# Reordering the first FFN input groups: split accumulation for groups 0 and 1 with partial sums kept in SBUF, groups 2 and 3 computed in between

A Trainium2 kernel in Tile, reviewed for correctness before it was run.

## The reference

~~~python
import math
import jax, jax.numpy as jnp
from jax import lax
import numpy as np
D_MODEL = 2048
BATCH = 1
SEQ = 256
DEPTH = 1
D_MIX = D_MODEL
D_MLSTM = D_MIX // 2
D_HGRN = D_MIX - D_MLSTM
M_HEADS = 4
M_DV = D_MLSTM // M_HEADS
M_DQK = M_DV // 2
H_HEADS = 8
H_DH = D_HGRN // H_HEADS
CONV_W = 4
CHUNK = 64
D_FF = int(math.ceil(8 * D_MODEL / 3 / 256)) * 256
N_MOD = 6
EPS = 1e-5
DEEPNORM_ALPHA = (2 * DEPTH) ** 0.25
DEEPNORM_BETA = (8 * DEPTH) ** -0.25
IN_COLS = (2 * M_HEADS * M_DQK,
           D_MLSTM,
           D_MLSTM,
           M_HEADS,
           M_HEADS,
           D_HGRN,
           D_HGRN,
           D_HGRN,
           D_HGRN)
D_IN = sum(IN_COLS)
SPLIT_IDX = tuple(int(s) for s in np.cumsum(IN_COLS)[:-1])
kernel_name = "hymba_mlstm_hgrn2_deepnorm_adaln"
def layer_norm(x, g, b):
    xf = x.astype(jnp.float32)
    mu = xf.mean(-1, keepdims=True)
    var = jnp.square(xf - mu).mean(-1, keepdims=True)
    return ((xf - mu) * lax.rsqrt(var + EPS)).astype(x.dtype) * g + b
def head_norm(h, w, center):
    hf = h.astype(jnp.float32)
    if center:
        hf = hf - hf.mean(-1, keepdims=True)
    hf = hf * lax.rsqrt(jnp.square(hf).mean(-1, keepdims=True) + EPS)
    return hf.reshape(h.shape[0], h.shape[1], -1) * w
def causal_dwconv(x, w, b):
    T = x.shape[1]
    xp = jnp.pad(x, ((0, 0), (CONV_W - 1, 0), (0, 0)))
    return sum(w[j] * xp[:, j:j + T] for j in range(CONV_W)) + b
def to_chunks(a):
    B, T = a.shape[:2]
    a = a.reshape((B, T // CHUNK, CHUNK) + a.shape[2:])
    return jnp.moveaxis(a, (1, 3), (0, 2))
def from_chunks(a):
    a = jnp.moveaxis(a, (0, 2), (1, 3))
    return a.reshape((a.shape[0], -1) + a.shape[3:])
def mlstm_chunkwise(q, k, v, ig, fg):
    f32 = jnp.float32
    B, T, H, dk = q.shape
    dv = v.shape[-1]
    q = q.astype(f32) * dk ** -0.5
    k = k.astype(f32)
    v = v.astype(f32)
    log_f = jax.nn.log_sigmoid(fg.astype(f32))
    ig = ig.astype(f32)
    causal = jnp.tril(jnp.ones((CHUNK, CHUNK), dtype=bool))
    def step(carry, xs):
        C_prev, n_prev, m_prev = carry
        qc, kc, vc, ic, lfc = xs
        b = jnp.cumsum(lfc, axis=-1)
        logD = jnp.where(causal, b[..., :, None] - b[..., None, :] + ic[..., None, :], -jnp.inf)
        m_inter = b + m_prev[..., None]
        m_t = jnp.maximum(m_inter, logD.max(-1))
        Dw = jnp.exp(logD - m_t[..., None])
        w_inter = jnp.exp(m_inter - m_t)
        S = jnp.einsum('bhtd,bhsd->bhts', qc, kc) * Dw
        num = jnp.einsum('bhts,bhsv->bhtv', S, vc) + w_inter[..., None] * jnp.einsum('bhtd,bhdv->bhtv', qc, C_prev)
        den = S.sum(-1) + w_inter * jnp.einsum('bhtd,bhd->bht', qc, n_prev)
        h = num / jnp.maximum(jnp.abs(den), jnp.exp(-m_t))[..., None]
        b_last = b[..., -1]
        log_w_end = b_last[..., None] - b + ic
        m_new = jnp.maximum(b_last + m_prev, log_w_end.max(-1))
        w_end = jnp.exp(log_w_end - m_new[..., None])
        decay = jnp.exp(b_last + m_prev - m_new)
        C_new = decay[..., None, None] * C_prev + jnp.einsum('bhs,bhsd,bhsv->bhdv', w_end, kc, vc)
        n_new = decay[..., None] * n_prev + jnp.einsum('bhs,bhsd->bhd', w_end, kc)
        return (C_new, n_new, m_new), h
    init = (jnp.zeros((B, H, dk, dv), f32), jnp.zeros((B, H, dk), f32), jnp.zeros((B, H), f32))
    xs = (to_chunks(q), to_chunks(k), to_chunks(v), to_chunks(ig), to_chunks(log_f))
    _, hs = lax.scan(step, init, xs)
    return from_chunks(hs)
def hgrn2_chunkwise(q, f_pre, i, lb):
    f32 = jnp.float32
    B, T, H, dh = q.shape
    q = jax.nn.silu(q.astype(f32))
    f_pre = f_pre.astype(f32)
    log_f = jnp.logaddexp(jnp.log(lb), jnp.log1p(-lb) + jax.nn.log_sigmoid(f_pre))
    k = (1.0 - lb) * jax.nn.sigmoid(-f_pre)
    v = i.astype(f32)
    causal = jnp.tril(jnp.ones((CHUNK, CHUNK), dtype=bool))[:, :, None]
    def step(S_prev, xs):
        qc, kc, vc, lfc = xs
        b = jnp.cumsum(lfc, axis=2)
        rel = jnp.where(causal, b[:, :, :, None, :] - b[:, :, None, :, :], -jnp.inf)
        A = jnp.einsum('bhtd,bhsd,bhtsd->bhts', qc, kc, jnp.exp(rel))
        o = jnp.einsum('bhts,bhsv->bhtv', A, vc) + jnp.einsum('bhtd,bhdv->bhtv', qc * jnp.exp(b), S_prev)
        b_last = b[:, :, -1:, :]
        S_new = jnp.exp(b_last[:, :, 0, :])[..., None] * S_prev + jnp.einsum('bhsd,bhsv->bhdv', kc * jnp.exp(b_last - b), vc)
        return S_new, o
    init = jnp.zeros((B, H, dh, dh), f32)
    xs = (to_chunks(q), to_chunks(k), to_chunks(v), to_chunks(log_f))
    _, os_ = lax.scan(step, init, xs)
    return from_chunks(os_)
def token_mixer(u, w_in, conv_w, conv_b, b_ig, b_fg, mnorm_w, hnorm_w, lb, w_out):
    B, T, _ = u.shape
    proj = u @ w_in
    qk_m, v_m, o_m, ig, fg, q_h, f_h, i_h, g_h = jnp.split(proj, SPLIT_IDX, axis=-1)
    qk_m = jax.nn.silu(causal_dwconv(qk_m, conv_w, conv_b))
    q_m, k_m = jnp.split(qk_m, 2, axis=-1)
    h_m = mlstm_chunkwise(q_m.reshape(B, T, M_HEADS, M_DQK), k_m.reshape(B, T, M_HEADS, M_DQK),
                          v_m.reshape(B, T, M_HEADS, M_DV), ig + b_ig, fg + b_fg)
    y_m = head_norm(h_m, mnorm_w, True) * jax.nn.sigmoid(o_m.astype(jnp.float32))
    shp = (B, T, H_HEADS, H_DH)
    h_h = hgrn2_chunkwise(q_h.reshape(shp), f_h.reshape(shp), i_h.reshape(shp), lb.reshape(H_HEADS, H_DH))
    y_h = head_norm(h_h, hnorm_w, False) * jax.nn.silu(g_h.astype(jnp.float32))
    y = jnp.concatenate([y_m, y_h], axis=-1).astype(u.dtype)
    return y @ w_out
def swiglu(u, w_gate, w_up, w_down):
    return (jax.nn.silu(u @ w_gate) * (u @ w_up)) @ w_down
def setup_inputs(seed: int = 0) -> dict:
    key = jax.random.key(seed)
    ks = jax.random.split(key, 24)
    n = jax.random.normal
    D = D_MODEL
    return {
        "x": n(ks[0], (BATCH, SEQ, D), jnp.float32),
        "c": n(ks[1], (BATCH, D), jnp.float32),
        "w_mod": n(ks[2], (DEPTH, D, N_MOD * D), jnp.float32) * (0.5 * D ** -0.5),
        "b_mod": 0.01 * n(ks[3], (DEPTH, N_MOD * D), jnp.float32),
        "w_in": n(ks[4], (DEPTH, D, D_IN), jnp.float32) * D ** -0.5,
        "conv_w": n(ks[5], (DEPTH, CONV_W, 2 * M_HEADS * M_DQK), jnp.float32) * CONV_W ** -0.5,
        "conv_b": 0.01 * n(ks[6], (DEPTH, 2 * M_HEADS * M_DQK), jnp.float32),
        "b_igate": 0.1 * n(ks[7], (DEPTH, M_HEADS), jnp.float32),
        "b_fgate": jnp.linspace(3.0, 6.0, M_HEADS, dtype=jnp.float32) + 0.1 * n(ks[8], (DEPTH, M_HEADS), jnp.float32),
        "mlstm_norm_w": 1.0 + 0.02 * n(ks[9], (DEPTH, D_MLSTM), jnp.float32),
        "hgrn_norm_w": 1.0 + 0.02 * n(ks[10], (DEPTH, D_HGRN), jnp.float32),
        "lb_logits": 0.1 * n(ks[11], (DEPTH, D_HGRN), jnp.float32),
        "w_out": n(ks[12], (DEPTH, D_MIX, D), jnp.float32) * (D_MIX ** -0.5 * DEEPNORM_BETA),
        "ln1_g": 1.0 + 0.02 * n(ks[13], (DEPTH, D), jnp.float32),
        "ln1_b": 0.01 * n(ks[14], (DEPTH, D), jnp.float32),
        "w_gate": n(ks[15], (DEPTH, D, D_FF), jnp.float32) * D ** -0.5,
        "w_up": n(ks[16], (DEPTH, D, D_FF), jnp.float32) * D ** -0.5,
        "w_down": n(ks[17], (DEPTH, D_FF, D), jnp.float32) * (D_FF ** -0.5 * DEEPNORM_BETA),
        "ln2_g": 1.0 + 0.02 * n(ks[18], (DEPTH, D), jnp.float32),
        "ln2_b": 0.01 * n(ks[19], (DEPTH, D), jnp.float32),
    }
def reference(x, c, w_mod, b_mod, w_in, conv_w, conv_b, b_igate, b_fgate, mlstm_norm_w, hgrn_norm_w,
              lb_logits, w_out, ln1_g, ln1_b, w_gate, w_up, w_down, ln2_g, ln2_b):
    p = jax.nn.softmax(lb_logits.astype(jnp.float32), axis=0)
    cs = jnp.cumsum(p, axis=0)
    lb_all = cs - cs[0:1]
    c_act = jax.nn.silu(c)
    for l in range(DEPTH):
        mod = c_act @ w_mod[l] + b_mod[l]
        sh1, sc1, g1, sh2, sc2, g2 = jnp.split(mod[:, None, :], N_MOD, axis=-1)
        u = x * (1.0 + sc1) + sh1
        y = token_mixer(u, w_in[l], conv_w[l], conv_b[l], b_igate[l], b_fgate[l],
                        mlstm_norm_w[l], hgrn_norm_w[l], lb_all[l], w_out[l])
        x = layer_norm(DEEPNORM_ALPHA * x + (1.0 + g1) * y, ln1_g[l], ln1_b[l])
        u = x * (1.0 + sc2) + sh2
        y = swiglu(u, w_gate[l], w_up[l], w_down[l])
        x = layer_norm(DEEPNORM_ALPHA * x + (1.0 + g2) * y, ln2_g[l], ln2_b[l])
    return x
_first_inputs = setup_inputs
def setup_inputs(seed=0):
    import zlib
    import numpy as np
    out = dict(_first_inputs(seed))
    spreads = {}
    factors = {'b_mod': 5.032,
     'conv_b': 8.0,
     'b_igate': 64.0,
     'mlstm_norm_w': 37.952,
     'hgrn_norm_w': 30.743,
     'ln1_b': 5.252,
     'ln2_g': 8.16,
     'ln2_b': 16.567}
    for name, (base, spread) in spreads.items():
        noise = np.random.default_rng([zlib.crc32(name.encode()), seed]).standard_normal(out[name].shape)
        drawn = base * np.exp(spread * noise) if base else spread * noise
        out[name] = __import__('jax').numpy.asarray(drawn.astype(out[name].dtype))
    for name, factor in factors.items():
        out[name] = (out[name] * factor).astype(out[name].dtype)
    return out
_narrow_inputs = setup_inputs
def setup_inputs(seed=0):
    out = dict(_narrow_inputs(seed))
    wider = {'mlstm_norm_w': 4.64, 'hgrn_norm_w': 4.18, 'ln2_g': 3.22, 'ln2_b': 3.23}
    for name, times in wider.items():
        mean = out[name].mean()
        out[name] = (mean + times * (out[name] - mean)).astype(out[name].dtype)
    return out
_drawn_inputs = setup_inputs
def setup_inputs(seed=0):
    import zlib
    import numpy as np
    out = dict(_drawn_inputs(seed))
    spreads = {}
    factors = {}
    for name, (base, spread) in spreads.items():
        noise = np.random.default_rng([zlib.crc32(name.encode()), seed]).standard_normal(out[name].shape)
        drawn = base * np.exp(spread * noise) if base else spread * noise
        out[name] = __import__('jax').numpy.asarray(drawn.astype(out[name].dtype))
    for name, factor in factors.items():
        out[name] = (out[name] * factor).astype(out[name].dtype)
    return out
~~~

## The kernel before

This version passed the check below.

Parts that the change does not touch are left out, as marked.

~~~python
import concourse.bass as bass
from concourse import mybir
F32 = mybir.dt.float32
F32R = mybir.dt.float32r
U8 = mybir.dt.uint8
AF = mybir.ActivationFunctionType
ALU = mybir.AluOpType
P = 128
T = 256
D = 2048
KT = D // P
DFF = 5632
FB = DFF // P
ALPHA = 2.0 ** 0.25
EPS = 1e-5
TINY = 2.0**-63
LOGMAX = 43.5
LEVELS = (2, 4, 8, 16, 32)
SECT = {"fq": 3080, "qk": 0, "i": 5128, "g": 6152, "v": 1024, "o": 2048}
ORDER = ("qk", "g", "i", "v")
def stages(*ends):
    out, done = [], {}
    for names, end in ends:
        for n in names.split():
            for i in range(1 if n == "fq" else 2):
                out.append((n, i, done.get((n, i), 0), end))
                done[n, i] = end
    return out
STAGES = stages(("fq qk g i v", 4), ("qk g i v", 8), ("fq qk g i v", 16), ("o", 16))
LAG = 0
FIRST = 34
MIX = (("qk g i", "first"), ("v", "second"), ("o", "p last n"))
NATIVE = ((), ())
PRI = dict(w=400, e=0, m=-200, c=2500)
SKEW = 14
PK = {}
_at = 0
for _n, _w in (("bmod", 96), ("cw", 32), ("cb", 8), ("mn", 8), ("hn", 8), ("lb", 8), ("l1g", 16), ("l1b", 16), ("l2g", 16), ("l2b", 16), ("big", 1), ("bfg", 1), ("c", 16)):
    PK[_n] = (_at, _at + _w)
    _at += _w
NPK = _at
NCST = 320
NMK = 384
PE_SECT = ()
DVE_SECT = ()
RATE = (0.45, 0.4, 0.5)
CFG = dict(big=10, med=10, wr=4, mr=2, wh=5, wl=5, s5=4, t=3, cm=2)
def win_plan():
    plan = []
    def cols(s, i, k0, n):
        c0 = SECT[s] + 512 * i
        for k in range(k0, k0 + n, 4):
            if s in "iv":
                plan.extend([(k, 2, c0, 512), (k + 2, 2, c0, 512)])
            else:
                plan.extend([(k, 4, c0, 256), (k, 4, c0 + 256, 256)])
    for s, i, k0, k1 in STAGES:
        if s == "fq":
            for k in range(k0, k1):
                for c in range(2):
                    plan.append((k, 1, SECT["fq"] + 1024 * c, 1024))
        else:
            cols(s, i, k0, k1 - k0)
    return plan
def build(nc, tc, d):
    from contextlib import ExitStack
    with ExitStack() as ctx:
        cst = ctx.enter_context(tc.tile_pool(name="cst", bufs=1))
        wr = ctx.enter_context(tc.tile_pool(name="wr", bufs=CFG["wr"]))
        wh = ctx.enter_context(tc.tile_pool(name="wh", bufs=CFG["wh"]))
        wl = ctx.enter_context(tc.tile_pool(name="wl", bufs=CFG["wl"]))
        mr = ctx.enter_context(tc.tile_pool(name="mr", bufs=CFG["mr"]))
        big = ctx.enter_context(tc.tile_pool(name="big", bufs=CFG["big"]))
        med = ctx.enter_context(tc.tile_pool(name="med", bufs=CFG["med"]))
        sm = ctx.enter_context(tc.tile_pool(name="sm", bufs=2))
        psp = ctx.enter_context(tc.tile_pool(name="psp", bufs=8, space=bass.MemoryType.PSUM))
        cnt = [0]
        def A(dt=F32, n=2048, name="a"):
            cnt[0] += 1
            return big.tile([P, n], dt, tag="a", name=f"{name}{cnt[0]}")
        def M(n=1024, name="m", dt=F32):
            cnt[0] += 1
            return med.tile([P, n], dt, tag="m", name=f"{name}{cnt[0]}")
        def ps():
            cnt[0] += 1
            return psp.tile([P, 512], F32, tag="ps", name=f"ps{cnt[0]}")
        def S(n, tag, p=P, bufs=None, dt=F32):
            cnt[0] += 1
            kw = {} if bufs is None else {"bufs": bufs}
            return sm.tile([p, n], dt, tag=tag, name=f"{tag}{cnt[0]}", **kw)
        sets = {AF.Exp: "natural_log_exp_and_others", AF.Ln: "natural_log_exp_and_others", AF.Silu: "silu_and_others", AF.Sigmoid: "sigmoid_and_others"}
        table = {"set": None, "load": None, "used": []}
        order = mybir.DependencyInfo(mybir.DependencyClass.NoSync, mybir.DependencyReason.DATA)
        def use_set(f):
            if table["set"] == sets[f]:
                return
            load = nc.scalar.preload_act_table_set(sets[f]).ins
            for i in table["used"]:
                tc.add_manual_dep(load, i.name, order, reason="table")
            table.update(set=sets[f], load=load, used=[])
        def act(out, in_, f, **kw):
            if f in sets:
                use_set(f)
            i = nc.scalar.activation(out, in_, f, **kw).ins
            if f in sets:
                tc.add_manual_dep(i, table["load"].name, order, reason="table")
                table["used"].append(i)
            return i
        tt = nc.vector.tensor_tensor
        ts = nc.vector.tensor_scalar
        stt = nc.vector.scalar_tensor_tensor
        mm = nc.tensor.matmul
        cb = cst.tile([P, D], F32, name="cb")
        nc.sync.dma_start(cb, d["c"].broadcast_to([P, D]))
        pk = cst.tile([P, NPK], F32, name="pk")
        nc.sync.dma_start(pk, d["pk"])
        kc = cst.tile([P, NCST], F32, name="kc")
        kr = cst.tile([P, 256], F32R, name="kr")
        mk = cst.tile([P, NMK], U8, name="mk")
# ... lines 120 to 122 left out
        eps = cst.tile([P, 1], F32, name="eps")
        nc.gpsimd.memset(eps, EPS)
        ones = {}
        for n in (128, 256):
            ones[n] = cst.tile([P, P], F32, name=f"ones{n}")
            nc.gpsimd.memset(ones[n], 1.0 / n)
        one = cst.tile([P, P], F32, name="one1")
        nc.gpsimd.memset(one, 1.0)
        for i in range(2):
            o = cb[:, 1024 * i : 1024 * i + 1024]
            act(o, o, AF.Silu)
        init = cst.tile([P, 96], F32, name="init")
        nc.vector.tensor_copy(init, pc("bmod", 0, 96))
        for s in (1, 2, 4, 5):
            ts(init[:, 16 * s : 16 * s + 16], pc("bmod", 16 * s, 16), 1.0, None, ALU.add)
        ca = cst.tile([P, 16], F32, name="ca")
        act(ca, pc("c", 0, 16), AF.Silu)
        modc = cst.tile([P, 96], F32, name="modc")
        def mod(j):
            t = mr.tile([P, D], F32, tag="m", name=f"m{j}")
            nc.sync.dma_start(t, d["wmod"][j])
            table["mod"] = nc.vector.tensor_tensor_reduce(t, t, cb, 1.0, init[:, j : j + 1], ALU.mult, ALU.add, modc[:, j : j + 1]).ins
            yield
        def run(gen):
            for _ in gen:
                pass
        def mod_pe(i, s):
            acc = psp.tile([P, 512], F32, tag="ps", name=f"mp{s}")
            for k in range(KT):
                t = mr.tile([P, 2048], F32, tag="m", name=f"mk{s}_{k}")
                nc.sync.dma_start(t, d["wmk"][KT * i + k])
                for j in range(4):
                    mm(acc[32 * j : 32 * j + 32, :], ca[:, k : k + 1].broadcast_to([P, 32]), t[:, 512 * j : 512 * j + 512], start=k == 0, stop=k == KT - 1, tile_position=(0, 32 * j), skip_group_check=True)
                if k < KT - 1:
                    yield
            row = S(512, "s5", bufs=CFG["s5"])
            act(row, acc, AF.Copy)
            o = ps()
            for j in range(4):
                nc.tensor.transpose(o[:, P * j : P * j + P], row[:, P * j : P * j + P], ident)
            for j in range(4):
                c = slice(16 * s + j, 16 * s + 16, 4)
                tt(modc[:, c], o[:, P * j : P * j + P : 32], init[:, c], ALU.add)
            yield
        def col(s, k):
            return modc[:, 16 * s + k : 16 * s + k + 1]
        def wtile(src, n=2048, cut=1024):
            for a in range(0, n, cut):
                m = min(cut, n - a)
                cnt[0] += 1
                r = wr.tile([P, 1024], F32, tag="w", name=f"wr{cnt[0]}")
                nc.sync.dma_start(r[:, :m], src[a // cut][:, :m])
                h = wh.tile([P, 1024], F32R, tag="h", name=f"wh{cnt[0]}")
                l = wl.tile([P, 1024], F32R, tag="l", name=f"wl{cnt[0]}")
                with tc.high_priority(PRI["w"]):
                    act(h[:, :m], r[:, :m], AF.Copy)
                    tt(l[:, :m], r[:, :m], h[:, :m].bitcast(F32), ALU.subtract)
                yield h, l
        def wraw(src):
            for a in range(2):
                cnt[0] += 1
                r = wr.tile([P, 1024], F32, tag="w", name=f"wr{cnt[0]}")
                nc.sync.dma_start(r, src[a])
                yield r, None
        def gN(bank, w, nk, n, u, k0, first, last):
            for b in range(n // P):
# ... lines 189 to 191 left out
        def split(hi, lo, src):
            act(hi, src, AF.Copy)
            tt(lo, src, hi.bitcast(F32), ALU.subtract)
        def pair(n):
            return [A(F32R, name=f"{n}h{i}") for i in range(2)], [A(F32R, name=f"{n}l{i}") for i in range(2)]
# ... lines 197 to 231 left out
        def evac(g, s, i, b):
            if s == "fq":
                o = acc["q" if i < 4 else "f"][:, (i % 4) * 512 : (i % 4) * 512 + 512]
            elif s in "iv":
                o = acc[s][:, i[1] * 1024 + i[0] * 512 : i[1] * 1024 + i[0] * 512 + 512]
            else:
                o = acc[s][:, i * 512 : i * 512 + 512]
            with tc.high_priority(PRI["e"]):
                if g == 0:
                    act(o, b, AF.Copy)
                else:
                    tt(o, b, o, ALU.add)
        wi = [0]
        def next_win():
# ... lines 246 to 250 left out
        def lower_bound():
            e, pr = lbt[:, 0:8], lbt[:, 8:16]
            tt(e, pc("lb", 0, 8), pc("lb", 0, 8), ALU.subtract)
            act(e, e, AF.Exp)
            nc.vector.reciprocal(pr, e)
            tt(pr, pr, e, ALU.mult)
            tt(lb, pr, pr, ALU.subtract)
            ts(oml, lb, -1.0, 1.0, ALU.mult, ALU.add)
        todo = [k for k in range(KT) for _ in range(3)]
        def prep(n):
            while len(todo) > 3 * (KT - n):
                k = todo.pop(0)
                w = len(todo) % 3
                if w == 2:
                    run(mod(16 + k))
                elif w == 1:
                    run(mod(k))
                else:
                    make_u(k)
        def fq_part(k0, k1):
            banks = [ps() for _ in range(8)]
            for k in range(k0, k1):
                prep(k + 1)
                if k == 3:
# ... lines 275 to 277 left out
                    nc.vector.tensor_copy(mk, mf)
                    act(kr[:, 0:P], ident, AF.Copy)
                    act(kr[:, P:], kc[:, 192:320], AF.Copy)
                for c, (h, l) in enumerate(next_win()):
                    gB(banks[4 * c : 4 * c + 4], h, l, 1, 1024, uh, ul, k, k == k0, k == k1 - 1)
                    yield
            if k1 == KT:
                next(ga)
            for i in range(8):
                evac(k0, "fq", i, banks[i])
        def tile_part(s, i, k0, k1):
            banks = [ps(), ps()]
            prep(k1)
            for k in range(k0, k1, 4):
                for c, (h, l) in enumerate(next_win()):
                    if s in "iv":
                        gA(banks, h, l, 2, 512, uh, ul, k + 2 * c, k == k0 and c == 0, k == k1 - 4 and c == 1)
                    else:
                        gB(banks[c : c + 1], h, l, 4, 256, uh, ul, k, k == k0, k == k1 - 4)
                    yield
            for j in range(2):
                evac(k0, s, (i, j) if s in "iv" else 2 * i + j, banks[j])
        def part(s, i, k0, k1):
            return fq_part(k0, k1) if s == "fq" else tile_part(s, i, k0, k1)
        def work(st):
            return sum((k1 - k0) * (4 if s == "fq" else 1) for s, i, k0, k1 in st)
        gt = {}
        def gates():
            raw = M(576, name="wg")
            nc.sync.dma_start(raw, d["wg"])
            h = wh.tile([P, 1024], F32R, tag="h", name="wgh")[:, :576]
            l = wl.tile([P, 1024], F32R, tag="l", name="wgl")[:, :576]
            with tc.high_priority(PRI["w"]):
                split(h, l, raw)
            o = psp.tile([P, 512], F32, tag="ps", name="gps")
            for k in range(KT):
                w = slice(36 * k, 36 * k + 36)
                mm(o[:36, :T], h[:, w], kt(uh, k), start=k == 0, stop=False, skip_group_check=True)
                mm(o[:36, :T], h[:, w], kt(ul, k), start=False, stop=False, skip_group_check=True)
                mm(o[:36, :T], l[:, w], kt(uh, k), start=False, stop=k == KT - 1, skip_group_check=True)
            yield
            r0, r1 = M(name="grow")[:4], M(name="grow")[:4]
            row = lambda i: (r0 if i < 4 else r1)[:, (i % 4) * T : (i % 4) * T + T]
            act(row(0), o[:4, :T], AF.Identity, bias=pc("big")[:4])
            act(row(1), o[32:36, :T], AF.Identity, bias=pc("bfg")[32:36])
# ... lines 323 to 326 left out
            nc.gpsimd.memset(row(3), 1.0)
            nc.vector.tensor_tensor_scan(row(4), row(3), row(1), 0.0, ALU.mult, ALU.add)
            tt(row(0), row(0), row(4), ALU.subtract)
            nc.vector.tensor_tensor_scan(row(5), row(3), row(0), 0.0, ALU.mult, ALU.max)
            tt(row(4), row(4), row(5), ALU.add)
            ts(row(6), row(5), -1.0, None, ALU.mult)
            ts(row(4), row(4), -LOGMAX, None, ALU.max)
            act(row(7), row(4), AF.Exp, scale=-1.0)
            yield
# ... lines 336 to 338 left out
            a = S(8, "acol", bufs=1)
            act(a, o[:, :8], AF.Copy)
            gt["a"], gt["rows"] = a, r1[:, 2 * T : 4 * T]
            yield
# ... lines 343 to 348 left out
        for st in head:
            gen = part(*st)
            unit = work([st]) / (2 * (st[3] - st[2]) if st[0] == "fq" else (st[3] - st[2]) // 2)
            for _ in gen:
                done += unit
                if done > start:
                    prep(min(KT, head[0][3] + (KT - head[0][3]) * (done - start) / (total - start)))
            if done == start:
                lower_bound()
# ... lines 358 to 360 left out
        def hgrn(hf):
            W = 1024
# ... lines 363 to 365 left out
            heads = [(4 * hf + h, slice(h * T, h * T + T)) for h in range(4)]
            act(q, q, AF.Silu)
            act(kk, f, AF.Sigmoid, scale=-1.0)
            for g, sl in heads:
                act(kk[:, sl], kk[:, sl], AF.Copy, scale=oml[:, g : g + 1])
            yield
            act(f, f, AF.Sigmoid)
# ... lines 373 to 387 left out
            G = q
            tt(G, q, f, ALU.mult)
            AT = A4 = None
            for li, c in enumerate((1, 2, 4, 8, 16, 32, 64)):
# ... lines 392 to 414 left out
                if c == 32:
                    AT = [M(768, name="AT") for _ in range(2)]
# ... lines 417 to 427 left out
            for e in range(2):
                act(A4[e][:, :, 1, :], o[:, T * e : T * e + T].rearrange("p (h t) -> p h t", h=2), AF.Copy)
            yield
            for hp in range(2):
# ... lines 432 to 443 left out
                act(rs, rs, AF.Exp, scale=-0.5)
                tt(rs, o, rs, ALU.mult)
                for j in range(2):
                    h = 2 * hp + j
                    stt(q[:, h * T : h * T + T], rs[:, j * T : j * T + T], pc("hn", 4 * hf + h), gg[:, h * T : h * T + T], ALU.mult, ALU.mult)
                yield
        def conv():
            x = acc["qk"]
            for b in range(8):
# ... lines 453 to 455 left out
                for j in (2, 1, 0):
                    s = 3 - j
                    stt(y[:, s:], x[:, o : o + T - s], pc("cw", 8 * j + b), y[:, s:], ALU.mult, ALU.add)
                act(x[:, o : o + T], y, AF.Silu)
                if b % 2:
                    yield
        def mlstm_p():
            qk = acc["qk"]
            gt["pr"] = [M(768, name="pr") for _ in range(2)]
            for h in range(4):
# ... lines 466 to 477 left out
                mm(s[:, T : T + P], k[:, P:T], q[:, P:T], start=True, stop=True, skip_group_check=True)
                stt(pr, s[:, :384], P ** -0.5, pr, ALU.mult, ALU.mult)
                yield
        def b2(ap):
# ... lines 482 to 484 left out
        def mlstm_n():
# ... lines 486 to 488 left out
            for i in range(2):
                for n in (2 * i, 2 * i + 1, 4 + 2 * i, 5 + 2 * i):
                    act(v8[:, n], v8[:, n], AF.Copy, accum_out=vs[:, n : n + 1])
                    ts(vs[:, n : n + 1], vs[:, n : n + 1], -1.0 / 256, None, ALU.mult)
                    act(v8[:, n], v8[:, n], AF.Identity, bias=vs[:, n : n + 1])
                yield
            for h in range(4):
# ... lines 496 to 516 left out
                mm(dn[:, :T], ones[256], sq[:, T:], start=False, stop=True, skip_group_check=True)
                tt(r2, dn[:, :T], r2, ALU.mult)
                act(r2, r2, AF.Ln, bias=eps)
                stt(ld, ld, 2.0, r2, ALU.mult, ALU.add)
                act(ld, ld, AF.Exp, scale=-0.5)
                tt(d3(hh), d3(nm), b2(ld), ALU.mult)
                yield
        def hgrn_f():
# ... lines 525 to 527 left out
        def mlstm_f():
            yy["h0"], yy["l0"] = A(F32R, name="yh"), A(F32R, name="yl")
            for b in range(8):
                o = slice(b * T, b * T + T)
                stt(gt["hm"][:, o], gt["hm"][:, o], pc("mn", b), O[:, o], ALU.mult, ALU.mult)
                if b % 2:
                    o = slice(b * T - T, b * T + T)
                    split(yy["h0"][:, o], yy["l0"][:, o], gt["hm"][:, o])
        def step(gen):
            return next(gen, 0) is None
        from itertools import chain
        gt["x"] = 0
        order2 = list(range(32, 48)) + [j + k for k in range(KT) for j in (64, 48)]
        modq = (None for j in order2[:FIRST] for _ in mod(j))
        credit = [0.0]
        def mods_some(a):
            credit[0] += a
            while credit[0] >= 1:
                credit[0] -= 1
                next(modq, 0)
# ... lines 548 to 575 left out
        def second():
            yield from conv()
            act(acc["g"], acc["g"], AF.Silu)
            yield
        def last():
# ... lines 581 to 583 left out
        PLAN = [(a.split(), chain(*[gens[x][0] for x in b.split()]), sum(gens[x][1] for x in b.split())) for a, b in MIX]
        V = acc["v"]
        for names, gen, n in PLAN:
            sts = [st for st in tail if st[0] in names]
            if names == ["o"]:
                acc["o"] = A(name="o") if "o" not in acc else acc["o"]
            steps = sum((st[3] - st[2]) // 2 for st in sts)
            c = 0.0
            for st in sts:
                for _ in part(*st):
                    c += n / steps
                    while c >= 1:
                        c -= 1
                        step(gen)
                    mods_some(RATE[1 if names == ["o"] else 0])
            run(gen)
        O = acc["o"]
# ... lines 601 to 609 left out
        def bcast(s):
            o = A(name="bc")
            for c in range(4):
                bank = ps()
                for j in range(4):
                    nc.tensor.transpose(bank[:, P * j : P * j + P], col(s, 4 * c + j).broadcast_to([P, P]), ident)
                act(o[:, 512 * c : 512 * c + 512], bank, AF.Copy)
            return o
        def w1(src, spare=False):
            cnt[0] += 1
            r = wr.tile([P, 1024], F32, tag="w", name=f"wr{cnt[0]}")
# ... lines 621 to 623 left out
            else:
                h = wh.tile([P, 1024], F32R, tag="h", name=f"wh{cnt[0]}")
                l = wl.tile([P, 1024], F32R, tag="l", name=f"wl{cnt[0]}")
            with tc.high_priority(PRI["w"]):
                act(h, r, AF.Copy)
                table["low"] = tt(l, r, h.bitcast(F32), ALU.subtract).ins
            return h, l
        def three(banks, h, l, a, b, first, last):
            for i, o in enumerate(banks):
                w = slice(512 * i, 512 * i + 512)
# ... lines 634 to 638 left out
        st = [S(24, f"st{t}", bufs=1) for t in range(2)]
        def resid(t, c, bank, gate, scale):
            w = slice(512 * c, 512 * c + 512)
            m = S(512, "s5", bufs=CFG["s5"])
            tt(m, bank, gate[:, w], ALU.mult)
            if scale is None:
                tt(z[t][:, w], z[t][:, w], m, ALU.add)
            else:
                stt(z[t][:, w], z[t][:, w], scale, m, ALU.mult, ALU.add)
        def stat(t, c):
            nc.vector.bn_stats(st[t][:, 6 * c : 6 * c + 6], z[t][:, 512 * c : 512 * c + 512])
# ... lines 650 to 660 left out
        sc = cst.tile([P, 32], F32, name="sc")
        Ac, Bc = sc[:, 0:16], sc[:, 16:32]
        banks = {}
        for part in (1, 0):
            for c in range(4):
# ... lines 666 to 669 left out
                for p in range(4):
                    tiles.append(w1(d["wo"][16 * (1 - part) + 4 * c + p]))
                    if part or c < 3:
                        mods_some(RATE[2])
                    if not skew:
                        for t in range(2):
                            for j in range(2):
                                k = 8 * part + 2 * p + j
                                w = slice(512 * j, 512 * j + 512)
                                three([banks[c][t]], tiles[-1][0][:, w], tiles[-1][1][:, w], half(yh, k, t), half(yl, k, t), part == 1 and k == 8, part == 0 and k == 7)
                if skew:
                    for t in range(2):
                        for p in range(4):
                            for j in range(2):
                                k = 2 * p + j
                                w = slice(512 * j, 512 * j + 512)
                                three([banks[c][t]], tiles[p][0][:, w], tiles[p][1][:, w], half(yh, k, t), half(yl, k, t), False, k == 7)
                if part == 0:
                    for t in range(2):
# ... lines 689 to 692 left out
        late = order2[FIRST:]
        def some(n):
            for _ in range(n):
                if late:
                    run(mod(late.pop(0)))
                    after(table["mod"], normed[1])
        def affine1(c):
            w = slice(4 * c, 4 * c + 4)
            tt(Ac[:, w], pc("l1g", 4 * c, 4), modc[:, 64 + 4 * c : 68 + 4 * c], ALU.mult)
            tt(Bc[:, w], pc("l1b", 4 * c, 4), modc[:, 64 + 4 * c : 68 + 4 * c], ALU.mult)
            tt(Bc[:, w], Bc[:, w], modc[:, 48 + 4 * c : 52 + 4 * c], ALU.add)
        with tc.high_priority(PRI["c"] + 500):
            affine1(0)
            affine1(1)
        u2h = [M(name="u2h", dt=F32R) for _ in range(4)]
        u2l = [M(name="u2l", dt=F32R) for _ in range(4)]
        def u2(tiles, k, t):
            return tiles[k // 4][:, (k % 4) * T + t * P : (k % 4) * T + t * P + P]
        def norm1(t):
            mu, rs = norm(t)
            for c in range(4):
                w = slice(512 * c, 512 * c + 512)
                table["norm"] = ts(z[t][:, w], z[t][:, w], mu, rs, ALU.subtract, ALU.mult).ins
        def after(i, first):
            tc.add_manual_dep(i, first.name, order, reason="late")
        zt = {}
        def turn(t, c):
            bank = ps()
            for j in range(4):
                nc.tensor.transpose(bank[:, P * j : P * j + P], z[t][:, 512 * c + P * j : 512 * c + P * j + P], ident)
            if c < 2:
                zt[t, c] = bank
                return
            if t == 0:
                zt[c] = M(name="zt")
            zt[t, c] = zt[c][:, 512 * t : 512 * t + 512]
            act(zt[t, c], bank, AF.Copy)
        def make_u2(t, c):
            u = S(512, "s5", bufs=CFG["s5"])
            for j in range(4):
                k = 4 * c + j
                w = slice(P * j, P * j + P)
                act(u[:, w], zt[t, c][:, w], AF.Identity, scale=Ac[:, k : k + 1], bias=Bc[:, k : k + 1])
            def part(x):
                return x[c].rearrange("p (k t) -> p k t", t=T)[:, :, t * P : t * P + P]
            u3 = u.rearrange("p (k t) -> p k t", t=P)
            act(part(u2h), u3, AF.Copy)
            tt(part(u2l), u3, part(u2h).bitcast(F32), ALU.subtract)
        NG = DFF // 512
        hid = {}
        rows = {}
        def spill(name):
            o = A(name="bc")
            i = nc.sync.dma_start(o, d[name].broadcast_to([P, D])).ins
            after(i, table["load_w"])
            return o
        def swi(g, t, gate, up):
            s = S(512, "s5", bufs=CFG["s5"])
            act(s, gate, AF.Silu)
            tt(s, s, up, ALU.mult)
            rows[g, t] = s
        def flip(g):
            hd = A(F32R, name="hid")
            hid[g] = hd
            for b in range(2):
                bank = ps()
                for t in range(2):
                    for j in range(2):
                        nc.tensor.transpose(bank[:, j * T + t * P : j * T + t * P + P], rows[g, t][:, (2 * b + j) * P : (2 * b + j) * P + P], ident)
                w = slice(512 * b, 512 * b + 512)
                split(hd[:, w], hd[:, 1024 + 512 * b : 1536 + 512 * b], bank)
        def hslice(k, t, lo):
            a = 1024 * lo + (k % 4) * T + t * P
            return hid[k // 4][:, a : a + P]
        def ffn_in(gs):
            bk = {(g, t, i): ps() for t in range(2) for g in gs for i in range(2)}
            held = {}
            def block(k, t):
                for g in gs:
                    h, l = held[k, g]
                    three([bk[g, t, 0], bk[g, t, 1]], h, l, u2(u2h, k, t), u2(u2l, k, t), k == 0, k == KT - 1)
            return bk, held, block
        with tc.high_priority(PRI["c"]):
            norm1(0)
            for c in range(4):
                turn(0, c)
                if c < 2:
                    make_u2(0, c)
        normed = [table["norm"]]
        with tc.high_priority(PRI["c"] - 500):
            norm1(1)
        normed.append(table["norm"])
        use_set(AF.Silu)
        tc.add_manual_dep(table["load"], table["var"].name, order, reason="table")
        bk, held, block = ffn_in((0, 1))
        for k in range(2):
            for g in range(2):
                held[k, g] = w1(d["wf"][g * KT + k])
                if k or g:
                    after(table["low"], normed[0])
            block(k, 0)
        with tc.high_priority(PRI["c"] - 500):
            for c in range(4):
                turn(1, c)
                if c < 2:
                    make_u2(1, c)
        for k in range(2):
            block(k, 1)
        for k in range(2, KT):
            for g in range(2):
                held[k, g] = w1(d["wf"][g * KT + k])
            for t in range(2):
                block(k, t)
            some(2)
            for c in (2, 3):
                if k == 4 * c - 4:
                    some(max(0, len(late) - 8 * (3 - c)))
                    affine1(c)
                    make_u2(0, c)
                    make_u2(1, c)
        pend = []
        for g in range(2):
            for t in range(2):
                swi(g, t, bk[g, t, 0], bk[g, t, 1])
            pend.append(g)
        Ag, Ab = spill("l1g"), spill("l1b")
        def affine(t, c):
            w = slice(512 * c, 512 * c + 512)
            after(stt(z[t][:, w], z[t][:, w], ALPHA, Ag[:, w], ALU.mult, ALU.mult).ins, table["low"])
            stt(z[t][:, w], Ab[:, w], ALPHA, z[t][:, w], ALU.mult, ALU.add)
        mods = list(range(80, 96))
        fix = [(t, c) for t in range(2) for c in range(4)]
        def up_to(gs):
            for g in gs:
                bk, held, block = ffn_in((g,))
                for k in range(KT):
                    held[k, g] = w1(d["wf"][g * KT + k])
                    for t in range(2):
                        block(k, t)
                    if k == 2:
                        while pend:
                            flip(pend.pop(0))
                    if k % 4 == 3 and mods:
                        run(mod(mods.pop(0)))
                    if k % 8 == 7 and fix:
                        affine(*fix.pop(0))
                for t in range(2):
                    swi(g, t, bk[g, t, 0], bk[g, t, 1])
                pend.append(g)
        def down(k0, k1, G, last):
            for c in range(4):
                bk = [ps(), ps()]
                held = {}
                skew = SKEW if last and c == 3 else 0
                def pair(k, t):
                    for j in range(2):
                        w = slice(512 * j, 512 * j + 512)
                        three([bk[t]], held[k][0][:, w], held[k][1][:, w], hslice(k + j, t, 0), hslice(k + j, t, 1), k + j == k0, k + j == k1 - 1)
                for k in range(k0, k1, 2):
                    held[k] = w1(d["wd"][22 * c + k // 2], k >= k1 - skew and (k - k1) % 4 == 0)
                    if k < k1 - skew:
                        for t in range(2):
                            pair(k, t)
                    if k == k0 + 4:
                        while pend:
                            flip(pend.pop(0))
                for t in range(2):
                    for k in range(k1 - skew, k1, 2):
                        pair(k, t)
                    with tc.high_priority(PRI["c"] if last and c == 3 else 0):
                        resid(t, c, bk[t], G, None)
                        if last:
                            stat(t, c)
                    if last and c == 3:
                        finish(t)
        def finish(t):
            mu, rs = norm(t)
            for c in range(4):
                w = slice(512 * c, 512 * c + 512)
                stt(z[t][:, w], z[t][:, w], mu, Lg[:, w], ALU.subtract, ALU.mult)
                stt(z[t][:, w], z[t][:, w], rs, Lb[:, w], ALU.mult, ALU.add)
                nc.sync.dma_start(d["out"][t][:, w], z[t][:, w])
        up_to(range(2, 6))
        G2 = bcast(5)
        down(0, 24, G2, False)
        up_to(range(6, NG))
        use_set(AF.Exp)
        Lg, Lb = spill("l2g"), spill("l2b")
        down(24, 44, G2, True)
def lay(x, c, w_mod, b_mod, w_in, conv_w, conv_b, b_igate, b_fgate, mlstm_norm_w, hgrn_norm_w, lb_logits, w_out, ln1_g, ln1_b, w_gate, w_up, w_down, ln2_g, ln2_b):
    import numpy as np
    def tile(w, k0, nk, c0, n):
        return w[k0 * P : (k0 + nk) * P, c0 : c0 + n].reshape(nk, P, n).transpose(1, 0, 2).reshape(P, nk * n)
    def cols(v):
        return v.reshape(-1, P).T
    def few(v, at):
        return np.concatenate([np.zeros((at, 1), np.float32), v.reshape(-1, 1), np.zeros((P - at - v.size, 1), np.float32)])
    wm, wi, wo, wg, wu, wd = w_mod[0], w_in[0], w_out[0], w_gate[0], w_up[0], w_down[0]
    a = {}
    a["c"] = c.reshape(1, D)
    a["wmod"] = np.ascontiguousarray(wm.T).reshape(96, P, D)
    a["wmk"] = np.concatenate([wm[:, s * D : s * D + D].reshape(KT, P, D) for s in PE_SECT] or [wm[:1, :1].reshape(1, 1, 1)])
    a["x"] = x[0].T.reshape(4, 4, P, T).transpose(0, 2, 1, 3).reshape(4, P, 1024)
    a["pk"] = np.concatenate(
        [cols(b_mod), cols(conv_w), cols(conv_b), cols(mlstm_norm_w), cols(hgrn_norm_w), cols(lb_logits), cols(ln1_g), cols(ln1_b), cols(ln2_g), cols(ln2_b), few(b_igate, 0), few(b_fgate, 32), cols(c)],
        axis=1,
    )
    pl = win_plan()
    a["win"] = np.stack([np.concatenate([tile(wi, *p), tile(wi, *q)], axis=1) for p, q in zip(pl[::2], pl[1::2])])
    z = np.zeros((D, 28), np.float32)
    a["wg"] = tile(np.concatenate([wi[:, 3072:3076], z, wi[:, 3076:3080]], axis=1), 0, KT, 0, 36)
    a["wo"] = np.stack([tile(wo, 8 * part + 2 * p, 2, 512 * i, 512) for part in (1, 0) for i in range(4) for p in range(4)])
    a["wf"] = np.stack([np.concatenate([tile(wg, k, 1, 512 * g, 512), tile(wu, k, 1, 512 * g, 512)], axis=1) for g in range(DFF // 512) for k in range(KT)])
    a["wd"] = np.stack([tile(wd, k, 2, 512 * c, 512) for c in range(4) for k in range(0, FB, 2)])
    a["xr"] = x[0].reshape(2, P, D)
    for n, v in (("l1g", ln1_g), ("l1b", ln1_b), ("l2g", ln2_g), ("l2b", ln2_b)):
        a[n] = v.reshape(1, D)
    kc = np.zeros((P, NCST), np.float32)
    s = np.arange(P)
    kc[:, 0:128] = np.eye(P)
    kc[:, 128:192] = (s[:, None] % 64) == np.arange(64)[None, :]
    kc[:, 192:320] = np.where(s[:, None] <= s[None, :], 0.0, -1e30)
    a["kc"] = kc
    mk = np.zeros((P, NMK), np.float32)
    for i, cc in enumerate((1, 2, 4, 8, 16, 32)):
        ss, t = (s % 64)[:, None], np.arange(64)[None, :]
        mk[:, 64 * i : 64 * i + 64] = (ss // (2 * cc) == t // (2 * cc)) & (ss % (2 * cc) < cc) & (t % (2 * cc) >= cc)
    a["mk"] = mk
# ... lines 921 to 923 left out
def kernel(**inputs):
# ... lines 925 to 930 left out
    d = {k: nc.dram_tensor(f"in_{k}", v.shape, mybir.dt.from_np(v.dtype), kind="ExternalInput").ap() for k, v in arrays.items()}
    d["out"] = nc.dram_tensor("out_0", (2, P, D), F32, kind="ExternalOutput").ap()
# ... lines 933 to 938 left out
~~~

## The change

Only the first half of the normalised activations is ready when the FFN starts, so groups 0 and 1 now run over k = 0..7 and park their partial sums in two `kept` tiles. Groups 2 and 3 then run over all sixteen k blocks while the second half is prepared, and groups 0 and 1 finish with k = 8..15, with `swi` adding the kept halves before the SiLU and the product. Skewed pairs of k blocks let the t = 0 banks drain while t = 1 is still multiplying. The modulation rate in the output projection rises, and the late modulation columns are spread more thinly over the longer FFN start.

~~~diff
--- before.py
+++ after.py
@@ -42,9 +42,9 @@
 NCST = 320
 NMK = 384
 PE_SECT = ()
 DVE_SECT = ()
-RATE = (0.45, 0.4, 0.5)
+RATE = (0.45, 0.4, 0.6)
 CFG = dict(big=10, med=10, wr=4, mr=2, wh=5, wl=5, s5=4, t=3, cm=2)
 def win_plan():
     plan = []
     def cols(s, i, k0, n):
@@ -745,12 +745,18 @@
             o = A(name="bc")
             i = nc.sync.dma_start(o, d[name].broadcast_to([P, D])).ins
             after(i, table["load_w"])
             return o
-        def swi(g, t, gate, up):
+        def swi(g, t, gate, up, kept=None):
             s = S(512, "s5", bufs=CFG["s5"])
-            act(s, gate, AF.Silu)
-            tt(s, s, up, ALU.mult)
+            if kept is None:
+                act(s, gate, AF.Silu)
+                tt(s, s, up, ALU.mult)
+            else:
+                tt(s, gate, kept[0], ALU.add)
+                act(s, s, AF.Silu)
+                tt(kept[1], up, kept[1], ALU.add)
+                tt(s, s, kept[1], ALU.mult)
             rows[g, t] = s
         def flip(g):
             hd = A(F32R, name="hid")
             hid[g] = hd
@@ -763,15 +769,15 @@
                 split(hd[:, w], hd[:, 1024 + 512 * b : 1536 + 512 * b], bank)
         def hslice(k, t, lo):
             a = 1024 * lo + (k % 4) * T + t * P
             return hid[k // 4][:, a : a + P]
-        def ffn_in(gs):
+        def ffn_in(gs, k0=0, k1=KT):
             bk = {(g, t, i): ps() for t in range(2) for g in gs for i in range(2)}
             held = {}
             def block(k, t):
                 for g in gs:
                     h, l = held[k, g]
-                    three([bk[g, t, 0], bk[g, t, 1]], h, l, u2(u2h, k, t), u2(u2l, k, t), k == 0, k == KT - 1)
+                    three([bk[g, t, 0], bk[g, t, 1]], h, l, u2(u2h, k, t), u2(u2l, k, t), k == k0, k == k1 - 1)
             return bk, held, block
         with tc.high_priority(PRI["c"]):
             norm1(0)
             for c in range(4):
@@ -797,25 +803,65 @@
                 if c < 2:
                     make_u2(1, c)
         for k in range(2):
             block(k, 1)
-        for k in range(2, KT):
-            for g in range(2):
+        def load(gs, k):
+            for g in gs:
                 held[k, g] = w1(d["wf"][g * KT + k])
+        def skewed(gs, k0):
+            for t in range(2):
+                for k in (k0, k0 + 1):
+                    if t == 0:
+                        load(gs, k)
+                    block(k, t)
+                yield t
+        kept = {(g, t): A(name="kept")[:, 0:2048] if t == 0 else None for g in range(2) for t in range(2)}
+        for g in range(2):
+            o = kept[g, 0]
+            for t in range(2):
+                kept[g, t] = (o[:, 1024 * t : 1024 * t + 512], o[:, 1024 * t + 512 : 1024 * t + 1024])
+        for k in range(2, 6):
+            load((0, 1), k)
             for t in range(2):
                 block(k, t)
-            some(2)
+            some(1)
+        for t in skewed((0, 1), 6):
+            for g in range(2):
+                for i in range(2):
+                    act(kept[g, t][i], bk[g, t, i], AF.Copy)
+            some(1)
+        bk, held, block = ffn_in((2, 3))
+        for _ in skewed((2, 3), 0):
+            some(1)
+        for k in range(2, 14):
+            load((2, 3), k)
+            for t in range(2):
+                block(k, t)
+            some(1)
             for c in (2, 3):
                 if k == 4 * c - 4:
                     some(max(0, len(late) - 8 * (3 - c)))
                     affine1(c)
                     make_u2(0, c)
                     make_u2(1, c)
         pend = []
-        for g in range(2):
+        for t in skewed((2, 3), 14):
+            for g in (2, 3):
+                swi(g, t, bk[g, t, 0], bk[g, t, 1])
+        pend += [2, 3]
+        bk, held, block = ffn_in((0, 1), 8)
+        for _ in skewed((0, 1), 8):
+            pass
+        while pend:
+            flip(pend.pop(0))
+        for k in range(10, 14):
+            load((0, 1), k)
             for t in range(2):
-                swi(g, t, bk[g, t, 0], bk[g, t, 1])
-            pend.append(g)
+                block(k, t)
+        for t in skewed((0, 1), 14):
+            for g in range(2):
+                swi(g, t, bk[g, t, 0], bk[g, t, 1], kept[g, t])
+        pend += [0, 1]
         Ag, Ab = spill("l1g"), spill("l1b")
         def affine(t, c):
             w = slice(512 * c, 512 * c + 512)
             after(stt(z[t][:, w], z[t][:, w], ALPHA, Ag[:, w], ALU.mult, ALU.mult).ins, table["low"])
@@ -871,9 +917,9 @@
                 w = slice(512 * c, 512 * c + 512)
                 stt(z[t][:, w], z[t][:, w], mu, Lg[:, w], ALU.subtract, ALU.mult)
                 stt(z[t][:, w], z[t][:, w], rs, Lb[:, w], ALU.mult, ALU.add)
                 nc.sync.dma_start(d["out"][t][:, w], z[t][:, w])
-        up_to(range(2, 6))
+        up_to(range(4, 6))
         G2 = bcast(5)
         down(0, 24, G2, False)
         up_to(range(6, NG))
         use_set(AF.Exp)
~~~

## The check

The check is the build for the chip, then a run in the instruction-level simulator with its race detector on. The run must end, and the outputs must be finite and agree with the reference within bounds. The ways it can end:

A. it passes
B. a data race: two accesses to the same memory (SBUF, PSUM or DRAM) that nothing orders, a PSUM bank conflict among them
C. a semaphore race: a wait that different increments can meet, or an increment or clear that is not ordered with a wait and can change what the wait sees
D. deadlock or hang: instructions wait on each other for ever, whether the build finds the cycle, the simulator stops, or the run times out
E. NaN or inf turns up in an output or on the way
F. wrong values: finite, but they differ from the reference by more than the check allows
G. a read of memory that was never written or still holds another tile's data, or an access out of bounds
H. the build refuses the kernel: no space, an operand or instruction that the hardware rules do not allow, or a check of the builder such as low-precision accumulation
I. the chip stops the program with an error

## The review, before the run

**Late columns and u2 (safe).** `late` holds 14 entries. `some(1)` runs 4 + 2 + 2 = 8 times before the `range(2, 14)` loop, and 11 times by `affine1(2)` at k = 4, which needs 6. At k = 8 all are done before `affine1(3)`. The first pass over groups 0 and 1 touches only k = 0..7, so only `u2h[0]` and `u2h[1]`. Groups 2 and 3 reach k = 8 after `make_u2(·, 2)` and k = 12 after `make_u2(·, 3)`.

**Closures (safe).** `load` and `skewed` look up `held` and `block` late, and each generator is exhausted before the next `ffn_in` rebinds them.

**Partial sums (safe).** The first pass never sets the stop flag at k = 7. The Trainium skill's PSUM page says the last-matmul flag has no observable effect and that a synchronised partial read is allowed. The second pass restarts at `k == k0` = 8. Each `kept` add has one PSUM input.

**Row tiles and banks (tight).** `rows` of groups 2 and 3 hold all four `s5` slots, while groups 0 and 1 hold all eight banks before `flip(2)` can write. `tt(s, gate, kept[0], ...)` needs an `s5` slot. However, `tt(kept[1], up, kept[1], ALU.add)` needs none and frees an up bank, so the flips can proceed if the scheduler reorders.

**Work driven by `up_to` (least trusted).** The call shrinks from `range(2, 6)` to `range(4, 6)`, but `up_to` also drains two lists sized for four groups.
- `if k % 8 == 7 and fix: affine(*fix.pop(0))` gives two affines per group. Four groups drained all eight; two groups drain four. All of (1, 0..3) remain and are issued only in `up_to(range(6, NG))`, after `down(0, 24, ...)`.
- `if k % 4 == 3 and mods` gives four columns per group. Only 80..87 are produced before `G2 = bcast(5)`, which reads 80..95. Columns 88..95 of `modc` are still unwritten there.

**Slots of tag "a" (bufs = 10).**
- The lines allocating `z` are not shown. Two 2048-wide tiles fit neither `med` nor, by the SBUF sum, an enlarged `cst`, so they must be `A` tiles.
- Live at the first `down` are z (2), Ag and Ab (2), hid 0..4 (5) and G2 (1), which makes 10.
- `flip(5)`, run inside `down` at `k == k0 + 4`, needs an eleventh.
- Previously every affine was finished by then, so Ag and Ab were released and hid 5 could take a slot.
- Now their release waits for affine (1, c), which follows `resid(1, c, ...)` on the same `z[1]` bytes. That resid needs the matmuls for k = 20..23, which read hid 5. This is a cycle.

**Escape through hid 0.** hid 0 frees only after its reads in all four c passes. c = 0 holds 2 banks, the stuck `flip(5)` holds 2, and c = 1 and c = 2 hold 4, so c = 3 has no bank. The weights also jam: each c leaves its k = 20 and k = 22 tiles waiting, and `wh` and `wl` have 5 slots. z lasts to the end, and G2 is needed by every resid. Nothing else can be freed.

Tile finds a slot deadlock while building, so this comes before any simulated read. If a slot existed, the unwritten `modc` columns would put NaN into G2. Even with those written, the t = 1 rows would get their affine after the residual add and be wrong.

Chances: A 1%, B 1%, C 1%, D 79%, E 7%, F 3%, G 5%, H 2%, I 1%.

Forecast: D

## The result

The version deadlocked.

~~~text
DeadlockException: Deadlock detected!
Tile hid554_7117 (needed by I-7123, InstActivation from kernel.py::104) is waiting for a slot of tag 'a' of pool 'big' (bufs=10); all of that tag's slots are held by bc489_6359, bc490_6361, bc544_7036, hid467_6093, hid470_6108, hid498_6421, hid501_6436, hid526_6765, z300_4240, z301_4241.
Tile wh597_7726 (needed by I-7728, InstActivation from kernel.py::104) is waiting for a slot of tag 'h' of pool 'wh' (bufs=5); all of that tag's slots are held by wh564_7260, wh565_7278, wh580_7484, wh581_7502, wh596_7708.
Tile wr605_7804 (needed by I-7805, InstDMACopy from kernel.py::621) is waiting for a slot of tag 'w' of pool 'wr' (bufs=4); all of that tag's slots are held by wr597_7724, wr602_7750, wr603_7768, wr604_7786.
If the tiles on a line above must be live at the same time, raise bufs= for their tag or give some of them another tag.
  line 979, in kernel: with tile.TileContext(nc) as tc:
~~~

## The repair

A later version passed the same check. Against the failing version:

~~~diff
--- before.py
+++ after.py
@@ -842,51 +842,52 @@
                     some(max(0, len(late) - 8 * (3 - c)))
                     affine1(c)
                     make_u2(0, c)
                     make_u2(1, c)
         pend = []
         for t in skewed((2, 3), 14):
             for g in (2, 3):
                 swi(g, t, bk[g, t, 0], bk[g, t, 1])
         pend += [2, 3]
-        bk, held, block = ffn_in((0, 1), 8)
-        for _ in skewed((0, 1), 8):
-            pass
-        while pend:
-            flip(pend.pop(0))
-        for k in range(10, 14):
-            load((0, 1), k)
+        mods = list(range(80, 96))
+        for g in range(2):
+            bk, held, block = ffn_in((g,), 8)
+            for k in range(8, KT):
+                load((g,), k)
+                for t in range(2):
+                    block(k, t)
+                if k == 10:
+                    while pend:
+                        flip(pend.pop(0))
+                if k % 2:
+                    run(mod(mods.pop(0)))
             for t in range(2):
-                block(k, t)
-        for t in skewed((0, 1), 14):
-            for g in range(2):
                 swi(g, t, bk[g, t, 0], bk[g, t, 1], kept[g, t])
-        pend += [0, 1]
+            pend.append(g)
         Ag, Ab = spill("l1g"), spill("l1b")
         def affine(t, c):
             w = slice(512 * c, 512 * c + 512)
             after(stt(z[t][:, w], z[t][:, w], ALPHA, Ag[:, w], ALU.mult, ALU.mult).ins, table["low"])
             stt(z[t][:, w], Ab[:, w], ALPHA, z[t][:, w], ALU.mult, ALU.add)
-        mods = list(range(80, 96))
         fix = [(t, c) for t in range(2) for c in range(4)]
         def up_to(gs):
             for g in gs:
                 bk, held, block = ffn_in((g,))
                 for k in range(KT):
                     held[k, g] = w1(d["wf"][g * KT + k])
                     for t in range(2):
                         block(k, t)
                     if k == 2:
                         while pend:
                             flip(pend.pop(0))
                     if k % 4 == 3 and mods:
                         run(mod(mods.pop(0)))
-                    if k % 8 == 7 and fix:
+                    if k % 4 == 3 and fix:
                         affine(*fix.pop(0))
                 for t in range(2):
                     swi(g, t, bk[g, t, 0], bk[g, t, 1])
                 pend.append(g)
         def down(k0, k1, G, last):
             for c in range(4):
                 bk = [ps(), ps()]
                 held = {}
                 skew = SKEW if last and c == 3 else 0
~~~

## Which parts matter

Each of these was run through the same check:

- only the part of the repair at lines 851 to 863 (from `bk, held, block = ffn_in((0, 1), 8)`) of the failing version: deadlocked, as before
- only the part of the repair at lines 883 to 883 (from `if k % 8 == 7 and fix:`) of the failing version: produced NaN or inf ("NonfiniteError: ps547_7057 has 65536 nan elements, 100%")
- the repair without its part at lines 869 to 869 (from `mods = list(range(80, 96))`) of the failing version: produced NaN or inf ("NonfiniteError: ps547_7081 has 65536 nan elements, 100%")
- the repair without its part at lines 883 to 883 (from `if k % 8 == 7 and fix:`) of the failing version: deadlocked, as before

## Why

**Fault.** `up_to` drains two side lists at a fixed rate per group. The change shortens its first call from `range(2, 6)` to `range(4, 6)` and leaves the rates alone.

- `if k % 8 == 7 and fix:` gives two affines per group. Four groups drained all eight entries of `fix`. Two groups drain only the t = 0 entries, so (1, 0) to (1, 3) move into `up_to(range(6, NG))`, after `down(0, 24, G2, False)`.
- `if k % 4 == 3 and mods:` gives four columns per group. Only 80 to 87 are computed before `G2 = bcast(5)` reads 80 to 95.

**Reading the message.** Names carry the counter `cnt`, so they can be counted out.

- From bc489 and bc490 (`Ag`, `Ab`), `up_to` group 4 gives hid498 and hid501 (groups 0 and 1). Group 5 gives hid526 (group 4).
- hid467 and hid470 are groups 2 and 3. bc544 is `G2`, and z300 and z301 are `z`. That is ten holders for `bufs=10`.
- After ps545 to ps548 of `bcast`, `down` at c = 0 takes ps549 and ps550, then weights 551, 552 and 553 for k = 0, 2, 4. At `k == k0 + 4` comes `flip(5)`, whose tile is hid554, the waiter.

**Cycle.** In code order `Ag` and `Ab` are filled first, hid554 is written in `down` c = 0, and the last reads of `Ag` and `Ab` come in the later `up_to`. So hid554 waits for a slot that bc489 and bc490 keep until affine (1, c). That affine follows `resid(1, c, ...)` on the same `z[1]` columns. The resid waits for the matmuls of k = 20 to 23, which read hid554.

**No other release.** z300 and z301 live to `finish`, and `G2` serves the second `down` as well. The other five hid tiles are last read at c = 3. The weights block that pass: wh564, wh565, wh580, wh581 and wh596 are k = 20 and 22 of c = 0 and 1, and k = 20 of c = 2. The waiting wh597 is k = 22 of c = 2. First writes go in code order, so c = 3's `h` tiles cannot overtake it. wr597 and wr602 to wr604 then fill `wr`, and wr605, k = 6 of c = 3, waits.

**Repair.** Line 883, `k % 4 == 3 and fix`, gives four affines per group, so all eight precede `down`, as before the change.

- Alone it removes the deadlock, and the run then reports NaN in ps547. The repair without it deadlocks.
- It is a real cure. It also restores the arithmetic: an affine after `resid` would multiply the added FFN partial sum by `ALPHA` and `Ag`.

The NaN is the second fault, hidden behind the first. Counting as above, ps547 is the third bank of `bcast(5)`, columns 88 to 91. Lines 851 to 863 compute eight columns (k = 9, 11, 13, 15 for two groups). Removing line 869 stops the list from restarting at 80, so the two `up_to` groups compute 88 to 95. Without that removal the run again gave NaN in ps547.

Raising `bufs=`, as the message suggests, would leave the NaN and the late affines (not run).

**No part in it.** `RATE`, the `kept` tiles, the new arguments of `swi` and `ffn_in`, and the split first pass stay in the version that passed. The eight-bank second pass of groups 0 and 1 did not deadlock when line 883 alone was changed.

**Not settled.** No run separates the regrouping inside lines 851 to 863 from its `run(mod(mods.pop(0)))`. By the arithmetic only the latter is needed (not run).

## On a chip

The slot cycle is found while the kernel is built, so no program reaches a chip. If a slot were added and nothing else, a chip would read unwritten bytes of `modc` into `G2` and multiply the FFN sum already added to the t = 1 rows by `ALPHA` and `Ag`. That rests on the code, and no run on a chip is shown.

## The review in hindsight

The review was right in letter and cause. The deciding step was to treat the shorter `up_to(range(4, 6))` as a change to everything that `up_to` does on the side: "`up_to` also drains two lists sized for four groups." Counting two affines per group showed that (1, 0..3) fall behind `down`.

The slot list it drew up, "z (2), Ag and Ab (2), hid 0..4 (5) and G2 (1), which makes 10", is the tool's list of holders item for item. `z` was placed in tag "a" by inference from space, and z300 and z301 confirm it.

It then closed the way out, asking whether an older hid tile could be freed. Its remark that each c leaves its k = 20 and k = 22 weights waiting matches wh564, wh565, wh580, wh581 and wh596. The bank half of that argument is not confirmed, since no waiter of tag `ps` is listed, but the weight jam is enough.

It also predicted the NaN behind the deadlock, which two of the partial runs produced. Its tight place, the row tiles and eight banks before `flip(2)`, proved passable: hid467 and hid470 have their slots.

## What to carry to other kernels

When a loop that also drains side lists is given fewer trips, recount each list: trips times rate must still reach every entry before the first consumer of that entry. Here one shortened range left both `fix` and `mods` half drained, and the deadlock hid the NaN. When a build reports a slot deadlock, find the last reader of each holder in code order; if it stands after the waiter, ask whether work has slipped late before raising `bufs`.
